# A change to a kernel

A Trainium2 kernel in Tile. Each change is traced through the code before it is run; then its result is given, and at the end why.

## The inputs

From the reference program:

~~~python
D_MODEL = 1024
BATCH = 1
SEQ = 512
DEPTH = 2
HEAD_DIM = 64
ROT_DIM = HEAD_DIM // 4
ROPE_THETA = 500000.0
DIFF_HEADS = 4
DIFF_VDIM = 2 * HEAD_DIM
DIFF_QK_WIDTH = DIFF_HEADS * 2 * HEAD_DIM
DIFF_V_WIDTH = DIFF_HEADS * DIFF_VDIM
DIL_HEADS = 8
DIL_WIDTH = DIL_HEADS * HEAD_DIM
DIL_PATTERNS = ((128, 1), (512, 4), (2048, 16))
RNN_WIDTH = D_MODEL
LRU_BLOCKS = 16
LRU_BLOCK = RNN_WIDTH // LRU_BLOCKS
LRU_C = 8.0
CONV_WIDTH = 4
N_BRANCHES = 3
Q_BLOCK = 128
MEM_TOKENS = 256
XATTN_HEADS = 4
XATTN_HEAD_DIM = D_MODEL // XATTN_HEADS
FFN_HIDDEN = -(-8 * D_MODEL // (3 * 256)) * 256
DEEPNORM_ALPHA = (2 * DEPTH) ** 0.25
DEEPNORM_BETA = (8 * DEPTH) ** -0.25
LN_EPS = 1e-5
IN_SPLITS = (DIFF_QK_WIDTH, DIFF_QK_WIDTH, DIFF_V_WIDTH, RNN_WIDTH, RNN_WIDTH,
             DIL_WIDTH, DIL_WIDTH, DIL_WIDTH, N_BRANCHES * D_MODEL)
IN_WIDTH = sum(IN_SPLITS)
kernel_name = "hybrid_diffattn_rglru_dilated_deepnorm"
_drawn_inputs = setup_inputs
def setup_inputs(seed: int = 0) -> dict:
    key = jax.random.key(seed)
    ks = iter(jax.random.split(key, 32))
    nrm = lambda shape, scale: jax.random.normal(next(ks), shape, jnp.float32) * scale
    L, D = DEPTH, D_MODEL
    u = jax.random.uniform(next(ks), (L, RNN_WIDTH), jnp.float32, minval=0.9, maxval=0.999)
    p = u ** (1.0 / LRU_C)
    lru_lambda = jnp.log(p) - jnp.log1p(-p)
    return {
        "x": nrm((BATCH, SEQ, D), 1.0),
        "mem": nrm((BATCH, MEM_TOKENS, D), 1.0),
        "w_in": nrm((L, D, IN_WIDTH), D ** -0.5),
        "lam_qk": nrm((L, 4, HEAD_DIM), 0.1),
        "diff_subln": 1.0 + nrm((L, DIFF_VDIM), 0.05),
        "conv_w": nrm((L, CONV_WIDTH, RNN_WIDTH), CONV_WIDTH ** -0.5),
        "conv_b": nrm((L, RNN_WIDTH), 0.01),
        "gate_w": nrm((L, 2, LRU_BLOCKS, LRU_BLOCK, LRU_BLOCK), LRU_BLOCK ** -0.5),
        "gate_b": nrm((L, 2, RNN_WIDTH), 0.01),
        "lru_lambda": lru_lambda,
        "w_br_a": nrm((L, DIFF_V_WIDTH, D), DIFF_V_WIDTH ** -0.5),
        "w_br_b": nrm((L, RNN_WIDTH, D), RNN_WIDTH ** -0.5),
        "w_br_c": nrm((L, DIL_WIDTH, D), DIL_WIDTH ** -0.5),
        "w_out": nrm((L, D, D), D ** -0.5 * DEEPNORM_BETA),
        "ln1_g": 1.0 + nrm((L, D), 0.02),
        "ln1_b": nrm((L, D), 0.02),
        "xq": nrm((L, D, D), D ** -0.5),
        "xkv": nrm((L, D, 2 * D), D ** -0.5),
        "xo": nrm((L, D, D), D ** -0.5 * DEEPNORM_BETA),
        "ln2_g": 1.0 + nrm((L, D), 0.02),
        "ln2_b": nrm((L, D), 0.02),
        "w_up": nrm((L, D, 2 * FFN_HIDDEN), D ** -0.5),
        "w_down": nrm((L, FFN_HIDDEN, D), FFN_HIDDEN ** -0.5 * DEEPNORM_BETA),
        "ln3_g": 1.0 + nrm((L, D), 0.02),
        "ln3_b": nrm((L, D), 0.02),
    }
def setup_inputs(seed=0):
    import zlib
    import numpy as np
    out = dict(_drawn_inputs(seed))
    spreads = {}
    factors = {'diff_subln': 5.267, 'conv_b': 6.954, 'gate_b': 64.0}
    for name, (base, spread) in spreads.items():
        noise = np.random.default_rng([zlib.crc32(name.encode()), seed]).standard_normal(out[name].shape)
        drawn = base * np.exp(spread * noise) if base else spread * noise
        out[name] = __import__('jax').numpy.asarray(drawn.astype(out[name].dtype))
    for name, factor in factors.items():
        out[name] = (out[name] * factor).astype(out[name].dtype)
    return out
~~~

## The kernel

This version passes the check below.

~~~python
import math
from contextlib import ExitStack
import numpy as np
import concourse.bass as bass
import concourse.tile as tile
from concourse import mybir
from concourse.masks import make_identity
from concourse._compat import with_exitstack
F32 = mybir.dt.float32
F32R = mybir.dt.float32r
AF = mybir.ActivationFunctionType
ALU = mybir.AluOpType
AX = mybir.AxisListType
P = 128
D = 1024
S = 512
L = 2
MEM = 256
HID = 2816
NT = S // P
KT = D // P
ALPHA = (2 * L) ** 0.25
LN_EPS = 1e-5
COEF = 0.5 / ALPHA
EPS_LN = LN_EPS / (ALPHA * ALPHA)
GROUPS = ((0, 12), (12, 10))
OFF_AQ, OFF_AK, OFF_AV, OFF_RX, OFF_RG, OFF_CQ, OFF_CK, OFF_CV, OFF_GL = (
    0, 512, 1024, 1536, 2560, 3584, 4096, 4608, 5120)
NEG = -1.0e30
NCOLS = 65
class Step:
    def __init__(self, kind, chunks, **kw):
        self.kind = kind
        self.chunks = chunks
        self.act = None
        self.post = None
        self.pre = None
        self.need = ()
        self.pairs = 3
        self.__dict__.update(kw)
def make_program():
    chunks, steps = [], []
    def ch(name, l, k0, nk, c0, nc_):
        chunks.append((name, l, k0, nk, c0, nc_))
        return len(chunks) - 1
    def tile_step(name, l, c0, act, post, n0=0, n1=S, **kw):
        c = ch(name, l, 0, KT, c0, P)
        st = Step("a", [c], act=act, post=post, nk=KT, ncol=P, off=0, n0=n0, n1=n1, **kw)
        steps.append(st)
        return st
    def group(name, l, k0, nk, c0, act, post, pairs, tokens=NT, needs=None, pre=None):
        cs = [ch(name, l, k0 + 2 * k, 2, c0, 512) for k in range(nk // 2)]
        for t in range(tokens):
            st = Step("b", cs, act=act, post=post + (t,), t=t, pairs=pairs)
            if needs:
                st.need = tuple(n.format(t=t) for n in needs)
            if pre and t == 0:
                st.pre = pre
            steps.append(st)
    for l in range(L):
        def a_heads(h0, h1):
            for h in range(h0, h1):
                tile_step("w_in", l, OFF_AQ + P * h, "x", ("rope", l, "A", h, 0), pairs=6)
                tile_step("w_in", l, OFF_AK + P * h, "x", ("rope", l, "A", h, 1), pairs=6)
        if l == 0:
            a_heads(0, 2)
            group("w_in", l, 0, KT, OFF_AV, "x", ("v", l, "A"), 6)
            a_heads(2, 4)
        else:
            group("w_in", l, 0, KT, OFF_AV, "x", ("v", l, "A"), 6,
                  needs=("x%d_3_{t}" % (l - 1),))
            a_heads(0, 4)
        group("w_in", l, 0, KT, OFF_CV, "x", ("v", l, "C"), 6)
        for u in range(4):
            tile_step("w_in", l, OFF_CQ + P * u, "x", ("rope", l, "C", u, 0))
            tile_step("w_in", l, OFF_CK + P * u, "x", ("rope", l, "C", u, 1))
        def branch(name, l, br, need):
            for n in range(0, KT, 2):
                if br == "C" and n == 0:
                    continue
                gates(l, br, n)
                if br == "C" and n == 2:
                    project(name, l, br, 0, need)
                project(name, l, br, n, need)
        def gates(l, br, n):
            for m in (n, n + 1):
                tile_step("w_in", l, OFF_GL + {"A": 0, "B": D, "C": 2 * D}[br] + P * m, "x",
                          ("gate", l, br, m))
        def project(name, l, br, n, need):
            c = ch(name, l, 0, 4, P * n, 2 * P)
            for m in (0, 1):
                st = Step("a", [c], act="o" + br, post=("merge", l, br, n + m), nk=4, ncol=2 * P,
                          off=P * m, n0=0, n1=S, need=(need,))
                steps.append(st)
        branch("w_br_a", l, "A", "oA%d" % l)
        gates(l, "C", 0)
        branch("w_br_c", l, "C", "oC%d" % l)
        for n in range(KT):
            st = tile_step("w_in", l, OFF_RX + P * n, "x", ("rx", l, n))
            if n == 0:
                st.pre = ("gw", l)
            tile_step("w_in", l, OFF_RG + P * n, "x", ("rg", l, n))
        for n in range(KT):
            tile_step("w_in", l, OFF_GL + D + P * n, "x", ("gate", l, "B", n))
        for n in range(KT):
            tile_step("w_br_b", l, P * n, "oB", ("merge", l, "B", n), need=("oB%d" % l,))
        for h in range(2):
            group("w_out", l, 0, KT, 512 * h, "m", ("ln", l, 1, h), 5,
                  pre=("mem", l) if h == 0 else None, needs=("m%d" % l,))
        for kt in range(KT):
            tile_step("xkv", l, P * kt, "mem", ("memk", l, kt), n0=0, n1=MEM, pairs=5)
        group("xkv", l, 0, KT, D, "mem", ("memv", l, 0), 6, tokens=2)
        for kt in range(KT):
            tile_step("xq", l, P * kt, "x", ("xq", l, kt), pairs=5,
                      need=tuple("x%d_1_%d" % (l, t) for t in range(NT)))
        group("xkv", l, 0, KT, D + 512, "mem", ("memv", l, 1), 6, tokens=2)
        for h in range(2):
            group("xo", l, 0, KT, 512 * h, "ox", ("ln", l, 2, h), 6,
                  needs=("ox%d_{t}" % l,))
        for gi, (j0, nj) in enumerate(GROUPS):
            if gi == 0:
                cs = [ch("w_up", l, 0, KT, HID * (i % 2) + P * (i // 2), P) for i in range(4)]
                for hf in range(2):
                    for i in range(4):
                        steps.append(Step(
                            "a", [cs[i]], act="x", nk=KT, ncol=P, off=0,
                            n0=256 * hf, n1=256 * hf + 256, bank="up%d" % i,
                            post=("up", l, i // 2, i % 2) if hf else None, pairs=6,
                            need=("x%d_2_%d" % (l, 2 * hf), "x%d_2_%d" % (l, 2 * hf + 1))))
            for j in range(j0 + (2 if gi == 0 else 0), j0 + nj):
                tile_step("w_up", l, P * j, "x", ("up", l, j, 0), pairs=6)
                tile_step("w_up", l, HID + P * j, "x", ("up", l, j, 1), pairs=6)
            for h in range(2):
                group("w_down", l, j0, nj, 512 * h, "h",
                      ("ln", l, 3, h) if gi else ("acc", l, h), 7)
    return chunks, steps
@with_exitstack
def kernel_body(
    ctx: ExitStack,
    tc: tile.TileContext,
    x_in: bass.AP,
    xT_in: bass.AP,
    memT_in: bass.AP,
    wts: bass.AP,
    cols_in: bass.AP,
    gw_in: bass.AP,
    lam_in: bass.AP,
    lnp_in: bass.AP,
    tabs_in: bass.AP,
    out: bass.AP,
):
    nc = tc.nc
    chunks, steps = make_program()
    NCH = len(chunks)
    cp = ctx.enter_context(tc.tile_pool(name="cp", bufs=1))
    big = ctx.enter_context(tc.tile_pool(name="big", bufs=1))
    psp = ctx.enter_context(tc.tile_pool(name="psp", bufs=1, space=bass.MemoryType.PSUM))
    ctx.enter_context(tc.manual_schedule())
    count = [0]
    def nm(s):
        count[0] += 1
        return "%s_%d" % (s, count[0])
    def a4(s, shape, dt=F32):
        return big.tile([P] + shape, dt, tag="a4", name=nm(s), bufs=38)
    def t2(s, width=S):
        return big.tile([P, width], F32, tag="t2", name=nm(s), bufs=14)
    def small(s):
        return big.tile([P, 16], F32, tag="sm", name=nm(s), bufs=24)
    def bank(s="ps"):
        return psp.tile([P, 512], F32, tag="bank", name=nm(s), bufs=8)
    def f(ap):
        return ap.bitcast(F32)
    V, A, G, T = nc.vector, nc.scalar, nc.gpsimd, nc.tensor
    def const(s, shape):
        return cp.tile([P] + shape, F32, tag=s, name=s)
    x_res = [const("x%d" % t, [D]) for t in range(NT)]
    tabs = const("tabs", [4, S])
    ropeC, ropeS, maskA, maskC = (tabs[:, i, :] for i in range(4))
    ident = const("ident", [P])
    cols = const("cols", [L, NCOLS])
    hb = const("hb", [L, 16])
    sp4 = const("sp4", [L, KT])
    nsp4 = const("nsp4", [L, KT])
    gain = const("gain", [L])
    neglam = const("neglam", [L])
    expo = const("expo", [1])
    def conv_w(l, k, n):
        return cols[:, l, k * 8 + n:k * 8 + n + 1]
    def conv_b(l, n):
        return cols[:, l, 32 + n:33 + n]
    last_use = [0] * NCH
    first_use = [None] * NCH
    for s, st in enumerate(steps):
        for c in st.chunks:
            last_use[c] = s
            if first_use[c] is None:
                first_use[c] = s
    raws, hi, lo = {}, {}, {}
    ptr = {"raw": 0, "split": 0}
    RAW_AHEAD = 3
    def load_raw():
        c = ptr["raw"]
        if c >= NCH:
            return
        raws[c] = a4("raw", [1024])
        nc.sync.dma_start(raws[c], wts[c])
        ptr["raw"] += 1
    def split_chunk(s):
        c = ptr["split"]
        while ptr["raw"] <= c:
            load_raw()
        h, lw, raw = a4("whi", [1024], F32R), a4("wlo", [1024], F32R), raws.pop(c)
        A.copy(h, raw)
        if steps[s].kind == "b" and steps[s].post[0] == "ln":
            G.tensor_tensor(lw, raw, f(h), ALU.subtract)
        else:
            V.tensor_tensor(lw, raw, f(h), ALU.subtract)
        hi[c], lo[c] = h, lw
        ptr["split"] += 1
    def refill(s, pairs, limit):
        n = 0
        while ptr["split"] < NCH and n < limit:
            done = sum(1 for c in hi if last_use[c] <= s)
            if len(hi) - done >= pairs:
                break
            split_chunk(min(s, len(steps) - 1))
            n += 1
        for c in [c for c in hi if last_use[c] <= s]:
            del hi[c], lo[c]
        while ptr["raw"] < min(NCH, ptr["split"] + RAW_AHEAD):
            load_raw()
    acts = {}
    done = {}
    active, queue = [], []
    def mark(k):
        done[k] = done.get(k, 0) + 1
    goals = {}
    for l in range(L):
        goals["oA%d" % l] = goals["oC%d" % l] = 16
        goals["oB%d" % l] = KT
        goals["m%d" % l] = KT
        for t in range(NT):
            goals["ox%d_%d" % (l, t)] = 4
    def met(k):
        return done.get(k, 0) >= goals.get(k, 1)
    def step_side(g):
        try:
            next(g)
            return True
        except StopIteration:
            return False
    def advance():
        for g in list(active):
            if not step_side(g):
                active.remove(g)
        if queue:
            g = queue.pop(0)
            if step_side(g):
                active.append(g)
    def new_act(name, n):
        acts[name] = [(a4(name + "h", [2, S], F32R), a4(name + "l", [2, S], F32R))
                      for _ in range((n + 1) // 2)]
        return acts[name]
    def act_of(name, kt):
        h, lw = acts[name][kt // 2]
        return h[:, kt % 2, :], lw[:, kt % 2, :]
    def attn_a(l, h, i, qk):
        w = (i + 1) * P
        st = small("st")
        pr = [t2("pr"), t2("pr")]
        for c in range(2):
            sc = bank("sc")
            T.matmul(sc[:, :w], qk[64 * c:64 * c + 64, 0, i * P:(i + 1) * P],
                     qk[64 * c:64 * c + 64, 1, :w], start=True, stop=True)
            V.tensor_tensor_reduce(pr[c][:, :w], sc[:, :w], maskA[:, (3 - i) * P:], -0.125, -NEG,
                                   ALU.add, ALU.min, st[:, c:c + 1])
        for c in range(2):
            A.activation(pr[c][:, :w], pr[c][:, :w], AF.Exp, scale=-1.0, bias=st[:, c:c + 1],
                         accum_out=st[:, 2 + c:3 + c])
        V.reciprocal(st[:, 4:6], st[:, 2:4])
        V.tensor_scalar(st[:, 6:7], st[:, 5:6], neglam[:, l:l + 1], None, ALU.mult)
        V.tensor_scalar(pr[0][:, :w], pr[0][:, :w], st[:, 4:5], None, ALU.mult)
        V.scalar_tensor_tensor(pr[0][:, :w], pr[1][:, :w], st[:, 6:7], pr[0][:, :w],
                               ALU.mult, ALU.add)
        yield
        tp = bank("tp")
        for j in range(i + 1):
            T.transpose(tp[:, j * P:(j + 1) * P], pr[0][:, j * P:(j + 1) * P], ident)
        wT = t2("wT")
        A.copy(wT[:, :w], tp[:, :w])
        yield
        o = bank("o")
        for j in range(i + 1):
            T.matmul(o[:, :P], wT[:, j * P:(j + 1) * P], acts["vA"][j][:, h * P:(h + 1) * P],
                     start=(j == 0), stop=(j == i))
        on = t2("on")
        A.activation(on[:, P:2 * P], o[:, :P], AF.Square, scale=1.0 / math.sqrt(P),
                     accum_out=st[:, 7:8])
        V.tensor_scalar(st[:, 8:9], st[:, 7:8], LN_EPS, None, ALU.add)
        G.tensor_tensor(st[:, 9:10], st[:, 8:9], expo, ALU.pow)
        V.tensor_scalar(on[:, :P], o[:, :P], st[:, 9:10], None, ALU.mult)
        yield
        ot = bank("ot")
        T.transpose(ot[:, :P], on[:, :P], ident)
        dh, dl = (a[:, i * P:(i + 1) * P] for a in act_of("oA", h))
        A.activation(dh, ot[:, :P], AF.Copy, scale=gain[:, l:l + 1])
        V.scalar_tensor_tensor(dl, ot[:, :P], gain[:, l:l + 1], f(dh), ALU.mult, ALU.subtract)
        mark("oA%d" % l)
    def attn_c(l, u, i, qk):
        w = (i + 1) * P
        st = small("st")
        pr = [t2("pr"), t2("pr")]
        for c in range(2):
            sc = bank("sc")
            T.matmul(sc[:, :w], qk[64 * c:64 * c + 64, 0, i * P:(i + 1) * P],
                     qk[64 * c:64 * c + 64, 1, :w], start=True, stop=True)
            V.tensor_tensor_reduce(pr[c][:, :w], sc[:, :w], maskC[:, (3 - i) * P:], -0.125, -NEG,
                                   ALU.add, ALU.min, st[:, c:c + 1])
        for c in range(2):
            A.activation(pr[c][:, :w], pr[c][:, :w], AF.Exp, scale=-1.0, bias=st[:, c:c + 1],
                         accum_out=st[:, 2 + c:3 + c])
        V.reciprocal(st[:, 4:6], st[:, 2:4])
        for c in range(2):
            V.tensor_scalar(pr[c][:, :w], pr[c][:, :w], st[:, 4 + c:5 + c], None, ALU.mult)
        yield
        wT = [t2("wT"), t2("wT")]
        for c in range(2):
            tp = bank("tp")
            for j in range(i + 1):
                T.transpose(tp[:, j * P:(j + 1) * P], pr[c][:, j * P:(j + 1) * P], ident)
            A.copy(wT[c][:, :w], tp[:, :w])
        yield
        o = bank("o")
        for c in range(2):
            for j in range(i + 1):
                T.matmul(o[64 * c:64 * c + 64, :P],
                         acts["vC"][j][:, (2 * u + c) * 64:(2 * u + c + 1) * 64],
                         wT[c][:, j * P:(j + 1) * P], start=(j == 0), stop=(j == i))
        dh, dl = (a[:, i * P:(i + 1) * P] for a in act_of("oC", u))
        A.copy(dh, o[:, :P])
        V.tensor_tensor(dl, o[:, :P], f(dh), ALU.subtract)
        mark("oC%d" % l)
    def attn_x(l, h, i, q):
        st = small("st")
        sc = bank("sc")
        for k in range(2):
            T.matmul(sc[:, :MEM], q[:, k, i * P:(i + 1) * P],
                     acts["mk"][h // 2][:, 2 * (h % 2) + k, :], start=(k == 0), stop=(k == 1))
        pr = t2("pr")
        V.tensor_reduce(st[:, 0:1], sc[:, :MEM], axis=AX.X, op=ALU.max)
        V.tensor_scalar(st[:, 1:2], st[:, 0:1], -0.0625, None, ALU.mult)
        A.activation(pr[:, :MEM], sc[:, :MEM], AF.Exp, scale=0.0625, bias=st[:, 1:2],
                     accum_out=st[:, 2:3])
        V.reciprocal(st[:, 3:4], st[:, 2:3])
        V.tensor_scalar(pr[:, :MEM], pr[:, :MEM], st[:, 3:4], None, ALU.mult)
        yield
        tp = bank("tp")
        for j in range(2):
            T.transpose(tp[:, j * P:(j + 1) * P], pr[:, j * P:(j + 1) * P], ident)
        wT = t2("wT")
        A.copy(wT[:, :MEM], tp[:, :MEM])
        yield
        o = bank("o")
        for k in range(2):
            for j in range(2):
                T.matmul(o[:, k * P:(k + 1) * P],
                         acts["mv"][j][:, h * 256 + k * P:h * 256 + (k + 1) * P],
                         wT[:, j * P:(j + 1) * P], start=(j == 0), stop=(j == 1))
        oh, ol = acts["ox"][h]
        ov = o[:, :2 * P].rearrange("p (a b) -> p a b", a=2)
        A.copy(oh[:, :, i * P:(i + 1) * P], ov)
        V.tensor_tensor(ol[:, :, i * P:(i + 1) * P], ov, f(oh[:, :, i * P:(i + 1) * P]),
                        ALU.subtract)
        mark("ox%d_%d" % (l, i))
    lnst, lnp = {}, {}
    def ln_item(l, which, t, waits):
        st, xt = lnst.pop(t), x_res[t]
        gb, bb = lnp["g"], lnp["b"]
        V.bn_aggr(st[:, 12:14], st[:, 0:12])
        V.tensor_scalar(st[:, 14:15], st[:, 13:14], EPS_LN, None, ALU.add)
        G.tensor_tensor(st[:, 15:16], st[:, 14:15], expo, ALU.pow)
        V.scalar_tensor_tensor(xt, xt, st[:, 12:13], gb, ALU.subtract, ALU.mult)
        V.scalar_tensor_tensor(xt, xt, st[:, 15:16], bb, ALU.mult, ALU.add)
        if l == L - 1 and which == 3:
            nc.sync.dma_start(out[t * P:(t + 1) * P, :], xt)
            return
        for _ in range(waits):
            yield
        if t == 0:
            new_act("x", KT)
        for q in range(2):
            tp = bank("tp")
            for k in range(4):
                T.transpose(tp[:, k * P:(k + 1) * P],
                            xt[:, (4 * q + k) * P:(4 * q + k + 1) * P], ident)
            for k in range(2):
                xh, xl = acts["x"][2 * q + k]
                src = tp[:, 2 * k * P:2 * (k + 1) * P].rearrange("p (a b) -> p a b", a=2)
                dh, dl = xh[:, :, t * P:(t + 1) * P], xl[:, :, t * P:(t + 1) * P]
                A.copy(dh, src)
                V.tensor_tensor(dl, src, f(dh), ALU.subtract)
        mark("x%d_%d_%d" % (l, which, t))
    bt = {}
    def b_item(l, n):
        xc = bt.pop(("xc", n))
        yield
        gwt = acts["gw"][n // 4]
        zr, zi = bank("zr"), bank("zi")
        T.matmul(zr, gwt[:, n % 4, 0, :], xc, start=True, stop=True)
        T.matmul(zi, gwt[:, n % 4, 1, :], xc, start=True, stop=True)
        tr, ti, a, m = t2("tr"), t2("ti"), t2("a"), t2("m")
        A.activation(tr, zr, AF.Tanh, scale=0.5, bias=hb[:, l, n:n + 1])
        A.activation(ti, zi, AF.Tanh, scale=0.5, bias=hb[:, l, 8 + n:9 + n])
        A.activation(a, tr, AF.Exp, scale=nsp4[:, l, n:n + 1], bias=nsp4[:, l, n:n + 1])
        A.activation(tr, tr, AF.Tanh, scale=sp4[:, l, n:n + 1], bias=sp4[:, l, n:n + 1])
        A.activation(m, a, AF.Square)
        V.scalar_tensor_tensor(m, m, 1.0, tr, ALU.add, ALU.mult)
        V.scalar_tensor_tensor(ti, ti, 1.0, xc, ALU.add, ALU.mult)
        A.activation(m, m, AF.Sqrt, scale=0.25)
        G.tensor_tensor(ti, ti, m, ALU.mult)
        yield
        V.tensor_tensor_scan(tr, a, ti, 0.0, ALU.mult, ALU.add)
        V.scalar_tensor_tensor(tr, bt.pop(("ge", n)), 0.5, tr, ALU.mult, ALU.mult)
        dh, dl = act_of("oB", n)
        A.copy(dh, tr)
        V.tensor_tensor(dl, tr, f(dh), ALU.subtract)
        mark("oB%d" % l)
    store = {}
    def post_rope(ps, l, br, h, which):
        key = (br, h)
        if which == 0:
            store[key] = a4("qk" + br, [2, S])
        dst = store[key][:, which, :]
        raw, sh = t2("raw"), t2("sh")
        A.copy(raw, ps)
        V.stream_shuffle(sh, ps, [(j + 8) % 16 if j < 16 else j for j in range(32)])
        G.tensor_tensor(raw, raw, ropeC, ALU.mult)
        V.tensor_tensor(sh, sh, ropeS, ALU.mult)
        V.tensor_tensor(dst, raw, sh, ALU.add)
        if which == 1:
            if br == "A":
                if h == 0:
                    new_act("oA", 4)
                make, name = attn_a, "vA"
            else:
                if h == 0:
                    new_act("oC", 4)
                make, name = attn_c, "vC"
            launch = [make(l, h, i, store[key]) for i in range(NT)]
            if br == "A" and done.get("vA%d" % l, 0) < NT:
                store.setdefault("waitA", []).extend(launch)
            else:
                queue.extend(launch)
    def post_v(ps, l, br, t):
        if t == 0:
            acts["v" + br] = []
        if t % 2 == 0:
            store["v"] = a4("v" + br, [2, S])
        d = store["v"][:, t % 2, :]
        acts["v" + br].append(d)
        A.copy(d, ps)
        mark("v%s%d" % (br, l))
        if t == NT - 1 and br == "A":
            queue.extend(store.pop("waitA", []))
    def post_gate(ps, l, br, n):
        if n % 2 == 0:
            store[("g", n // 2)] = a4("g", [2, S])
        A.activation(store[("g", n // 2)][:, n % 2, :], ps, AF.Tanh, scale=0.5)
    def post_merge(ps, l, br, n):
        g = store[("g", n // 2)][:, n % 2, :]
        if br == "A":
            if n % 2 == 0:
                store[("acc", n // 2)] = a4("acc", [2, S])
            V.scalar_tensor_tensor(store[("acc", n // 2)][:, n % 2, :], g, 1.0, ps,
                                   ALU.add, ALU.mult)
            return
        acc = store[("acc", n // 2)][:, n % 2, :]
        V.scalar_tensor_tensor(g, g, 1.0, ps, ALU.add, ALU.mult)
        V.tensor_tensor(acc, acc, g, ALU.add)
        if br == "B":
            if n == 0:
                acts["m"] = []
            if n % 2 == 0:
                acts["m"].append((a4("mh", [2, S], F32R), a4("ml", [2, S], F32R)))
            dh, dl = act_of("m", n)
            A.copy(dh, acc)
            V.tensor_tensor(dl, acc, f(dh), ALU.subtract)
            mark("m%d" % l)
    def post_rx(ps, l, n):
        if n == 0:
            acts["oB"] = []
        if n % 2 == 0:
            acts["oB"].append((a4("bh", [2, S], F32R), a4("bl", [2, S], F32R)))
        xp = t2("xp", S + 4)
        xc = t2("xc")
        V.memset(xp[:, 0:3], 0.0)
        A.copy(xp[:, 3:S + 3], ps)
        V.tensor_scalar(xc, xp[:, 0:S], conv_w(l, 0, n), conv_b(l, n), ALU.mult, ALU.add)
        for k in range(1, 4):
            V.scalar_tensor_tensor(xc, xp[:, k:k + S], conv_w(l, k, n), xc, ALU.mult, ALU.add)
        bt[("xc", n)] = xc
        g = b_item(l, n)
        next(g)
        active.append(g)
    def post_rg(ps, l, n):
        q, ge = t2("gq"), t2("ge")
        A.activation(q, ps, AF.Square)
        V.tensor_scalar(q, q, 0.044715, 1.0, ALU.mult, ALU.add)
        V.tensor_tensor(q, q, ps, ALU.mult)
        A.activation(q, q, AF.Tanh, scale=math.sqrt(2.0 / math.pi))
        V.scalar_tensor_tensor(ge, q, 1.0, ps, ALU.add, ALU.mult)
        bt[("ge", n)] = ge
    def post_ln(ps, l, which, half, t):
        if half == 0:
            lnst[t] = small("ln")
            if t == 0:
                load_lnp(l, which)
        xs = x_res[t][:, half * 512:(half + 1) * 512]
        co = {1: COEF, 2: 1.0 / ALPHA, 3: COEF}[which]
        V.scalar_tensor_tensor(xs, ps, co, xs, ALU.mult, ALU.add)
        V.bn_stats(lnst[t][:, 6 * half:6 * half + 6], xs)
        if half == 1:
            waits = 2 if which == 2 and t == NT - 1 else 1
            g = ln_item(l, which, t, waits)
            if step_side(g):
                active.append(g)
    def load_lnp(l, which):
        for i, k in enumerate("gb"):
            tl = a4("ln" + k, [1024])
            nc.sync.dma_start(tl, lnp_in[l, which - 1, i].partition_broadcast(P))
            lnp[k] = tl
    def post_acc(ps, l, half, t):
        xs = x_res[t][:, half * 512:(half + 1) * 512]
        V.scalar_tensor_tensor(xs, ps, COEF, xs, ALU.mult, ALU.add)
    def post_memk(ps, l, kt):
        if kt == 0:
            acts["mk"] = [a4("mk", [4, MEM]), a4("mk", [4, MEM])]
        A.copy(acts["mk"][kt // 4][:, kt % 4, :], ps[:, :MEM])
    def post_memv(ps, l, half, t):
        if half == 0 and t == 0:
            acts["mv"] = [a4("mv", [1024]), a4("mv", [1024])]
        A.copy(acts["mv"][t][:, 512 * half:512 * half + 512], ps)
        if half == 1 and t == 1:
            queue.extend(store.pop("waitX", []))
    def post_xq(ps, l, kt):
        h = kt // 2
        if kt == 0:
            new_act("ox", KT)
        if kt % 2 == 0:
            store["xq"] = a4("xq", [2, S])
        A.copy(store["xq"][:, kt % 2, :], ps)
        if kt % 2 == 1:
            items = [attn_x(l, h, i, store["xq"]) for i in range(NT)]
            if h < 2:
                queue.extend(items)
            else:
                store.setdefault("waitX", []).extend(items)
                if h == 3:
                    w = store["waitX"]
                    store["waitX"] = [w[k] for k in (0, 4, 1, 5, 2, 6, 3, 7)]
    def post_up(ps, l, j, which):
        if which == 0:
            g = t2("fg")
            A.activation(g, ps, AF.Tanh, scale=0.5)
            V.scalar_tensor_tensor(g, g, 1.0, ps, ALU.add, ALU.mult)
            store["fg", j] = g
            return
        g = store.pop(("fg", j))
        if j in (GROUPS[0][0], GROUPS[1][0]):
            acts["h"] = []
            store["j0"] = j
        if (j - store["j0"]) % 2 == 0:
            acts["h"].append((a4("hh", [2, S], F32R), a4("hl", [2, S], F32R)))
        dh, dl = act_of("h", j - store["j0"])
        V.tensor_tensor(g, g, ps, ALU.mult)
        A.copy(dh, g)
        V.tensor_tensor(dl, g, f(dh), ALU.subtract)
    POST = {"rope": post_rope, "v": post_v, "gate": post_gate, "merge": post_merge, "rx": post_rx,
            "rg": post_rg, "ln": post_ln, "acc": post_acc, "memk": post_memk, "memv": post_memv,
            "xq": post_xq, "up": post_up}
    def split_act(pairs, raws_):
        for (h, lw), r in zip(pairs, raws_):
            A.copy(h, r)
            V.tensor_tensor(lw, r, f(h), ALU.subtract)
    def pre_mem(l):
        rs = []
        acts["mem"] = []
        for q in range(2):
            r = a4("mraw", [4, MEM])
            nc.sync.dma_start(r, memT_in[:, 4 * q:4 * q + 4, :])
            h, lw = a4("mh", [4, MEM], F32R), a4("ml", [4, MEM], F32R)
            A.copy(h, r)
            V.tensor_tensor(lw, r, f(h), ALU.subtract)
            acts["mem"].append((h, lw))
    def pre_gw(l):
        acts["gw"] = []
        for q in range(2):
            g = a4("gw", [4, 2, P])
            nc.sync.dma_start(g, gw_in[l, :, 4 * q:4 * q + 4])
            acts["gw"].append(g)
    PRE = {"mem": pre_mem, "gw": pre_gw}
    banks = {}
    def emit_main(st):
        if st.kind == "a":
            key = getattr(st, "bank", None)
            if key is None:
                ps = bank("ps")
            else:
                if key not in banks:
                    banks[key] = bank("ps")
                ps = banks[key]
                if st.post:
                    del banks[key]
            c = st.chunks[0]
            for kt in range(st.nk):
                if st.act == "mem":
                    mh, ml = acts["mem"][kt // 4]
                    xh, xl = mh[:, kt % 4, :], ml[:, kt % 4, :]
                else:
                    xh, xl = act_of(st.act, kt)
                o = kt * st.ncol + st.off
                wh, wl = hi[c][:, o:o + P], lo[c][:, o:o + P]
                xh, xl = xh[:, st.n0:st.n1], xl[:, st.n0:st.n1]
                pv = ps[:, st.n0:st.n1]
                T.matmul(pv, wh, xh, start=(kt == 0), stop=False)
                T.matmul(pv, wh, xl, start=False, stop=False)
                T.matmul(pv, wl, xh, start=False, stop=(kt == st.nk - 1))
            return ps
        ps = bank("ps")
        n = 2 * len(st.chunks)
        for i in range(n):
            c = st.chunks[i // 2]
            if st.act == "mem":
                mh, ml = acts["mem"][i // 4]
                xh, xl = mh[:, i % 4, :], ml[:, i % 4, :]
            else:
                xh, xl = act_of(st.act, i)
            xh, xl = xh[:, st.t * P:(st.t + 1) * P], xl[:, st.t * P:(st.t + 1) * P]
            o = 512 * (i % 2)
            wh, wl = hi[c][:, o:o + 512], lo[c][:, o:o + 512]
            T.matmul(ps, xh, wh, start=(i == 0), stop=False)
            T.matmul(ps, xh, wl, start=False, stop=False)
            T.matmul(ps, xl, wh, start=False, stop=(i == n - 1))
        return ps
    load_raw()
    xr = []
    for q in range(4):
        r = a4("xr", [2, S])
        nc.sync.dma_start(r, xT_in[:, 2 * q:2 * q + 2, :])
        xr.append(r)
    load_raw()
    nc.sync.dma_start(tabs, tabs_in)
    new_act("x", KT)
    h0, l0, r0 = a4("whi", [1024], F32R), a4("wlo", [1024], F32R), raws.pop(0)
    A.copy(h0, r0)
    V.tensor_tensor(l0, r0, f(h0), ALU.subtract)
    hi[0], lo[0] = h0, l0
    ptr["split"] = 1
    split_act(acts["x"], xr)
    make_identity(nc, ident)
    V.memset(expo, -0.5)
    def setup_params():
        nc.sync.dma_start(cols, cols_in.rearrange("l p c -> p l c"))
        lq = t2("lq")
        nc.sync.dma_start(lq, lam_in.partition_broadcast(P))
        for t in range(NT):
            nc.sync.dma_start(x_res[t], x_in[t * P:(t + 1) * P, :])
        for l in range(L):
            A.activation(hb[:, l, :], cols[:, l, 40:56], AF.Copy, scale=0.5)
            li = 0.8 - 0.6 * math.exp(-0.3 * l)
            V.tensor_scalar(gain[:, l:l + 1], cols[:, l, 64:65], 1.0 - li, None, ALU.mult)
        s1, e, z, acc = small("s1"), small("e"), small("z"), small("acc")
        pr = t2("lp")
        for l in range(L):
            o = l * 256
            V.tensor_tensor(pr[:, o:o + 64], lq[:, o:o + 64], lq[:, o + 64:o + 128], ALU.mult)
            V.tensor_tensor(pr[:, o + 64:o + 128], lq[:, o + 128:o + 192], lq[:, o + 192:o + 256],
                            ALU.mult)
            V.tensor_reduce(s1[:, 2 * l:2 * l + 2],
                            pr[:, o:o + 128].rearrange("p (a b) -> p a b", a=2),
                            axis=AX.X, op=ALU.add)
        A.activation(s1[:, 4:8], s1[:, 0:4], AF.Exp)
        for l in range(L):
            li = 0.8 - 0.6 * math.exp(-0.3 * l)
            V.scalar_tensor_tensor(neglam[:, l:l + 1], s1[:, 5 + 2 * l:6 + 2 * l], -li,
                                   s1[:, 4 + 2 * l:5 + 2 * l], ALU.add, ALU.subtract)
        lam = cols[:, :, 56:64]
        zz, ee, aa = (t.rearrange("p (l n) -> p l n", l=2) for t in (z, e, acc))
        V.tensor_scalar(zz, lam, -1.0, None, ALU.mult)
        V.tensor_tensor(aa, zz, lam, ALU.max)
        A.activation(e, acc, AF.Exp, scale=-1.0)
        V.tensor_scalar(acc, e, 2.0, None, ALU.add)
        V.reciprocal(acc, acc)
        V.tensor_tensor(e, e, acc, ALU.mult)
        V.tensor_tensor(s1, e, e, ALU.mult)
        V.tensor_scalar(acc, s1, 1.0 / 21.0, None, ALU.mult)
        for k in range(9, 0, -1):
            V.scalar_tensor_tensor(acc, acc, 1.0 / (2 * k + 1), s1, ALU.add, ALU.mult)
        V.scalar_tensor_tensor(acc, acc, 1.0, e, ALU.add, ALU.mult)
        V.tensor_scalar(z, z, 0.0, 4.0, ALU.max, ALU.mult)
        fl = sp4.rearrange("p l n -> p (l n)")
        V.scalar_tensor_tensor(fl, acc, 8.0, z, ALU.mult, ALU.add)
        V.tensor_scalar(nsp4.rearrange("p l n -> p (l n)"), fl, -1.0, None, ALU.mult)
    prev = None
    refill(-1, 2, 1)
    for s, st in enumerate(steps):
        if prev is not None and prev[0].post:
            POST[prev[0].post[0]](prev[1], *prev[0].post[1:])
        if s == 1:
            setup_params()
        if st.pre:
            PRE[st.pre[0]](*st.pre[1:])
        advance()
        while not all(met(k) for k in st.need):
            assert active or queue, (s, st.need)
            advance()
        need = max(st.chunks) + 1
        while ptr["split"] < need:
            split_chunk(s)
        prev = (st, emit_main(st))
        refill(s, st.pairs, 2)
    POST[prev[0].post[0]](prev[1], *prev[0].post[1:])
    while active or queue:
        advance()
_INS = ["x_in", "xT_in", "memT_in", "wts", "cols_in", "gw_in", "lam_in", "lnp_in", "tabs_in"]
def _tables():
    pos = np.arange(S, dtype=np.float32)
    half = 8
    inv = np.power(np.float32(500000.0), (-2.0 * np.arange(half, dtype=np.float32) / 16).astype(np.float32))
    ang = (pos[None, :] * inv[:, None].astype(np.float32)).astype(np.float32)
    cos, sin = np.cos(ang), np.sin(ang)
    tabs = np.zeros((P, 4, S), np.float32)
    tabs[:, 0, :] = 1.0
    for b in (0, 64):
        tabs[b:b + 8, 0], tabs[b + 8:b + 16, 0] = cos, cos
        tabs[b:b + 8, 1], tabs[b + 8:b + 16, 1] = -sin, sin
    d = 384 + np.arange(P)[:, None] - np.arange(S)[None, :]
    tabs[:, 2] = np.where(d >= 0, 0.0, NEG)
    c = ((d >= 0) & (d <= 128)).astype(int) + ((d >= 0) & (d % 4 == 0)) + ((d >= 0) & (d % 16 == 0))
    tabs[:, 3] = np.where(c > 0, 8.0 * np.log(np.maximum(c, 1)), NEG)
    return tabs
def _layout(inp):
    inp = {k: np.asarray(v) for k, v in inp.items()}
    chunks, _ = make_program()
    wts = np.empty((len(chunks), P, 1024), np.float32)
    for i, (name, l, k0, nk, c0, ncol) in enumerate(chunks):
        w = inp[name][l][k0 * P:(k0 + nk) * P, c0:c0 + ncol]
        wts[i] = w.reshape(nk, P, ncol).transpose(1, 0, 2).reshape(P, 1024)
    x = inp["x"].reshape(S, D)
    xT = x.T.reshape(KT, P, S).transpose(1, 0, 2)
    memT = inp["mem"].reshape(MEM, D).T.reshape(KT, P, MEM).transpose(1, 0, 2)
    cols = np.zeros((L, P, NCOLS), np.float32)
    gw = np.zeros((L, P, KT, 2, P), np.float32)
    lnp = np.empty((L, 3, 2, D), np.float32)
    for l in range(L):
        for k in range(4):
            cols[l, :, k * 8:(k + 1) * 8] = inp["conv_w"][l, k].reshape(8, P).T
        cols[l, :, 32:40] = inp["conv_b"][l].reshape(8, P).T
        for g in range(2):
            cols[l, :, 40 + 8 * g:48 + 8 * g] = inp["gate_b"][l, g].reshape(8, P).T
            for n in range(16):
                o = 64 * (n % 2)
                gw[l, o:o + 64, n // 2, g, o:o + 64] = inp["gate_w"][l, g, n]
        cols[l, :, 56:64] = inp["lru_lambda"][l].reshape(8, P).T
        cols[l, :, 64] = inp["diff_subln"][l]
        for i in range(3):
            lnp[l, i, 0] = inp["ln%d_g" % (i + 1)][l]
            lnp[l, i, 1] = inp["ln%d_b" % (i + 1)][l]
    return {"x_in": x, "xT_in": xT, "memT_in": memT, "wts": wts, "cols_in": cols, "gw_in": gw,
            "lam_in": inp["lam_qk"].reshape(-1), "lnp_in": lnp, "tabs_in": _tables()}
def kernel(**inputs):
    import concourse.bacc as _bacc
    from concourse.bass_utils import run_bass_kernel_spmd as _run
    laid = _layout(inputs)
    nc = _bacc.Bacc("TRN2", target_bir_lowering=False, num_devices=1)
    arrays, args = {}, []
    for name in _INS:
        a = np.ascontiguousarray(laid[name])
        arrays[f"in_{name}_dram"] = a
        args.append(nc.dram_tensor(f"in_{name}_dram", a.shape, F32, kind="ExternalInput").ap())
    args.append(nc.dram_tensor("out_0_dram", (S, D), F32, kind="ExternalOutput").ap())
    with tile.TileContext(nc) as tc:
        kernel_body(tc, *args)
    r = _run(nc, [arrays], core_ids=[0])
    return np.asarray(r.results[0]["out_0_dram"]).reshape(1, S, D)
~~~

## The check

Each version is built for the chip and then run in the instruction-level simulator with its race detector on. The run must end, and the outputs must be finite and agree with the reference within bounds. A version can fail by a data race, a semaphore race, a deadlock, NaN or inf, wrong values, a read of memory that it has not written, or a refusal by the build. The simulator fills memory that was never written with NaN and refuses most reads of bytes that still belong to an earlier tile. Tile gives a tile its slot at its first write; tiles of one tag take their slots in the order in which the code first writes them, while other ready work may be reordered; a deadlock over slots is found when the kernel is built. The race detector takes semaphore waits and drains, with what follows from them, as order. Queue order serves between TensorE's matmuls and transposes, except in the row-tile case below; on another engine it does not order a compute instruction's write after an earlier compute instruction's read, whatever the distance. It also counts as data races, when nothing orders them, two engines on one PSUM bank and 32-partition quadrant, reads included; two matmuls from different row tiles of one tiling mode into one bank and quadrant; and two Pool instructions in which different Q7 cores both read or both write the same 16 partitions, the cores being counted from each operand's start partition. A wait on an engine's compute instruction covers its earlier compute instructions. Most reads of SBUF or PSUM bytes last written under another tensor's name are refused, padding included.

## Change 1, to the kernel above

~~~diff
--- before.py
+++ after.py
@@ -111,9 +111,9 @@
             tile_step("xkv", l, P * kt, "mem", ("memk", l, kt), n0=0, n1=MEM, pairs=5)
         group("xkv", l, 0, KT, D, "mem", ("memv", l, 0), 6, tokens=2)
         for kt in range(KT):
-            tile_step("xq", l, P * kt, "x", ("xq", l, kt), pairs=5,
+            tile_step("xq", l, P * kt, "x", ("xq", l, kt), pairs=4,
                       need=tuple("x%d_1_%d" % (l, t) for t in range(NT)))
-        group("xkv", l, 0, KT, D + 512, "mem", ("memv", l, 1), 6, tokens=2)
+        group("xkv", l, 0, KT, D + 512, "mem", ("memv", l, 1), 5, tokens=2)
         for h in range(2):
             group("xo", l, 0, KT, 512 * h, "ox", ("ln", l, 2, h), 6,
                   needs=("ox%d_{t}" % l,))
@@ -161,9 +161,9 @@
         count[0] += 1
         return "%s_%d" % (s, count[0])
     def a4(s, shape, dt=F32):
-        return big.tile([P] + shape, dt, tag="a4", name=nm(s), bufs=38)
+        return big.tile([P] + shape, dt, tag="a4", name=nm(s), bufs=37)
     def t2(s, width=S):
-        return big.tile([P, width], F32, tag="t2", name=nm(s), bufs=14)
+        return big.tile([P, width], F32, tag="t2", name=nm(s), bufs=16)
     def small(s):
         return big.tile([P, 16], F32, tag="sm", name=nm(s), bufs=24)
     def bank(s="ps"):
@@ -231,7 +231,7 @@
             load_raw()
     acts = {}
     done = {}
-    active, queue = [], []
+    active, queue, fresh = [], [], []
     def mark(k):
         done[k] = done.get(k, 0) + 1
     goals = {}
@@ -253,10 +253,13 @@
         for g in list(active):
             if not step_side(g):
                 active.remove(g)
-        if queue:
-            g = queue.pop(0)
-            if step_side(g):
-                active.append(g)
+        for _ in range(2 if queue and queue[0][0] == "x" else 1):
+            if queue:
+                g = queue.pop(0)[1]
+                if step_side(g):
+                    active.append(g)
+        active.extend(fresh)
+        fresh.clear()
     def new_act(name, n):
         acts[name] = [(a4(name + "h", [2, S], F32R), a4(name + "l", [2, S], F32R))
                       for _ in range((n + 1) // 2)]
@@ -408,23 +411,38 @@
         zr, zi = bank("zr"), bank("zi")
         T.matmul(zr, gwt[:, n % 4, 0, :], xc, start=True, stop=True)
         T.matmul(zi, gwt[:, n % 4, 1, :], xc, start=True, stop=True)
-        tr, ti, a, m = t2("tr"), t2("ti"), t2("a"), t2("m")
+        tr, ti = t2("tr"), t2("ti")
         A.activation(tr, zr, AF.Tanh, scale=0.5, bias=hb[:, l, n:n + 1])
         A.activation(ti, zi, AF.Tanh, scale=0.5, bias=hb[:, l, 8 + n:9 + n])
+        yield
+        if n % 2 == 0:
+            bt["m"] = a4("m", [2, S])
+        mp = bt["m"]
+        a, m = t2("a"), mp[:, n % 2, :]
         A.activation(a, tr, AF.Exp, scale=nsp4[:, l, n:n + 1], bias=nsp4[:, l, n:n + 1])
         A.activation(tr, tr, AF.Tanh, scale=sp4[:, l, n:n + 1], bias=sp4[:, l, n:n + 1])
         A.activation(m, a, AF.Square)
+        V.scalar_tensor_tensor(ti, ti, 1.0, xc, ALU.add, ALU.mult)
+        yield
         V.scalar_tensor_tensor(m, m, 1.0, tr, ALU.add, ALU.mult)
-        V.scalar_tensor_tensor(ti, ti, 1.0, xc, ALU.add, ALU.mult)
-        A.activation(m, m, AF.Sqrt, scale=0.25)
-        G.tensor_tensor(ti, ti, m, ALU.mult)
-        yield
-        V.tensor_tensor_scan(tr, a, ti, 0.0, ALU.mult, ALU.add)
-        V.scalar_tensor_tensor(tr, bt.pop(("ge", n)), 0.5, tr, ALU.mult, ALU.mult)
-        dh, dl = act_of("oB", n)
-        A.copy(dh, tr)
-        V.tensor_tensor(dl, tr, f(dh), ALU.subtract)
-        mark("oB%d" % l)
+        bt[("s", n)] = (a, ti, m)
+        if n % 2 == 0:
+            return
+        yield
+        A.activation(mp, mp, AF.Sqrt, scale=0.25)
+        yield
+        for k in (n - 1, n):
+            a, ti, m = bt[("s", k)]
+            G.tensor_tensor(ti, ti, m, ALU.mult)
+        yield
+        for k in (n - 1, n):
+            a, ti, m = bt.pop(("s", k))
+            V.tensor_tensor_scan(m, a, ti, 0.0, ALU.mult, ALU.add)
+            V.scalar_tensor_tensor(m, bt.pop(("ge", k)), 0.5, m, ALU.mult, ALU.mult)
+            dh, dl = act_of("oB", k)
+            A.copy(dh, m)
+            V.tensor_tensor(dl, m, f(dh), ALU.subtract)
+            mark("oB%d" % l)
     store = {}
     def post_rope(ps, l, br, h, which):
         key = (br, h)
@@ -446,7 +464,7 @@
                 if h == 0:
                     new_act("oC", 4)
                 make, name = attn_c, "vC"
-            launch = [make(l, h, i, store[key]) for i in range(NT)]
+            launch = [(br, make(l, h, i, store[key])) for i in range(NT)]
             if br == "A" and done.get("vA%d" % l, 0) < NT:
                 store.setdefault("waitA", []).extend(launch)
             else:
@@ -491,17 +509,15 @@
             acts["oB"] = []
         if n % 2 == 0:
             acts["oB"].append((a4("bh", [2, S], F32R), a4("bl", [2, S], F32R)))
-        xp = t2("xp", S + 4)
         xc = t2("xc")
-        V.memset(xp[:, 0:3], 0.0)
-        A.copy(xp[:, 3:S + 3], ps)
-        V.tensor_scalar(xc, xp[:, 0:S], conv_w(l, 0, n), conv_b(l, n), ALU.mult, ALU.add)
-        for k in range(1, 4):
-            V.scalar_tensor_tensor(xc, xp[:, k:k + S], conv_w(l, k, n), xc, ALU.mult, ALU.add)
+        V.tensor_scalar(xc, ps, conv_w(l, 3, n), conv_b(l, n), ALU.mult, ALU.add)
+        for k in range(2, -1, -1):
+            V.scalar_tensor_tensor(xc[:, 3 - k:], ps[:, :S - 3 + k], conv_w(l, k, n), xc[:, 3 - k:],
+                                   ALU.mult, ALU.add)
         bt[("xc", n)] = xc
         g = b_item(l, n)
         next(g)
-        active.append(g)
+        fresh.append(g)
     def post_rg(ps, l, n):
         q, ge = t2("gq"), t2("ge")
         A.activation(q, ps, AF.Square)
@@ -523,7 +539,7 @@
             waits = 2 if which == 2 and t == NT - 1 else 1
             g = ln_item(l, which, t, waits)
             if step_side(g):
-                active.append(g)
+                fresh.append(g)
     def load_lnp(l, which):
         for i, k in enumerate("gb"):
             tl = a4("ln" + k, [1024])
@@ -541,6 +557,7 @@
             acts["mv"] = [a4("mv", [1024]), a4("mv", [1024])]
         A.copy(acts["mv"][t][:, 512 * half:512 * half + 512], ps)
         if half == 1 and t == 1:
+            mark("vx%d" % l)
             queue.extend(store.pop("waitX", []))
     def post_xq(ps, l, kt):
         h = kt // 2
@@ -550,14 +567,11 @@
             store["xq"] = a4("xq", [2, S])
         A.copy(store["xq"][:, kt % 2, :], ps)
         if kt % 2 == 1:
-            items = [attn_x(l, h, i, store["xq"]) for i in range(NT)]
-            if h < 2:
+            items = [("x", attn_x(l, h, i, store["xq"])) for i in range(NT)]
+            if h < 2 or "vx%d" % l in done:
                 queue.extend(items)
             else:
                 store.setdefault("waitX", []).extend(items)
-                if h == 3:
-                    w = store["waitX"]
-                    store["waitX"] = [w[k] for k in (0, 4, 1, 5, 2, 6, 3, 7)]
     def post_up(ps, l, j, which):
         if which == 0:
             g = t2("fg")
@@ -704,6 +718,8 @@
     prev = None
     refill(-1, 2, 1)
     for s, st in enumerate(steps):
+        if s:
+            refill(s - 1, steps[s - 1].pairs, 2)
         if prev is not None and prev[0].post:
             POST[prev[0].post[0]](prev[1], *prev[0].post[1:])
         if s == 1:
@@ -712,15 +728,14 @@
             PRE[st.pre[0]](*st.pre[1:])
         advance()
         while not all(met(k) for k in st.need):
-            assert active or queue, (s, st.need)
+            assert active or queue or fresh, (s, st.need)
             advance()
         need = max(st.chunks) + 1
         while ptr["split"] < need:
             split_chunk(s)
         prev = (st, emit_main(st))
-        refill(s, st.pairs, 2)
     POST[prev[0].post[0]](prev[1], *prev[0].post[1:])
-    while active or queue:
+    while active or queue or fresh:
         advance()
 _INS = ["x_in", "xT_in", "memT_in", "wts", "cols_in", "gw_in", "lam_in", "lnp_in", "tabs_in"]
 def _tables():
~~~

### Trace

1. The diff in order:
- `xq` steps go to pairs=4, second `memv` group to 5: fewer `whi`/`wlo` tiles.
- `a4` goes from 38 to 37 slots, `t2` from 14 to 16.
- `fresh` is a new list. `advance` pops tuples, two if the head is "x", and merges `fresh` last.
- `b_item` is cut into more segments. `m` moves to an `a4` [2, S] tile shared by two n, with one Sqrt per pair, and the scan writes `m`.
- `post_rx` drops `xp` and convolves from the PSUM bank.
- `post_ln` appends to `fresh`. `mark("vx")` is added and the `waitX` reorder goes.
- `refill` moves to the head of the next iteration.

2. Space. Before: 38*4096 + 14*2064 = 155648 + 28896 = 184544 B, before padding of the 516-column `xp` slot. After: 37*4096 + 16*2048 = 151552 + 32768 = 184320 B. It shrinks, so it fits.

3. Does the moved `refill` change the order? Formerly it ended iteration s with `refill(s, st.pairs, 2)`. Now iteration s+1 opens with `refill(s - 1, steps[s - 1].pairs, 2)` in its own index, ahead of POST. Nothing stood between the two places. Only the call after the last step is lost, and by then every chunk is split. The order is identical.

4. Convolution. Old: xc[t] = sum over k of w_k * x[t-3+k]. New: k=3 writes all 512 columns from `ps`. k=2 adds `ps[:, :511]` into `xc[:, 1:]`, k=1 510 columns into `xc[:, 2:]`, k=0 509 into `xc[:, 3:]`. Widths match and the missing history counts as zero. Each VectorE instruction has one PSUM tensor input; the Trainium skill's PSUM page allows at most one. `xc` is read and written at identical addresses. No unwritten byte is read.

5. `b_item` timing, with rx n at step 2n and rg n at 2n+1. `xc` is written at 2n+1 and the generator joins `active` after that advance. Gate matmuls with `tr`, `ti` come at 2n+2, `a` and `m` at 2n+3, `(m+1)*tr` at 2n+4. Odd n continues: Sqrt at 2n+5, GpSimd multiply at 2n+6, scans at 2n+7.
For n=0,1 both halves of `m` are written by steps 3 and 5 and multiplied by 4 and 6, and Sqrt over `mp` is at 7. Could `bt["m"]` be replaced too soon? Item 2 sets it at 7, while item 1 fetched it at 5 and keeps `mp`. For n=7 the scans land at 21, the sixth gate step, before `need=oB`. `ge` of n is written at 2n+2, earlier than its pop. `("s", n-1)` exists from 2n+2. The arithmetic equals the old form: the scan's output tile differs, and the old value of `m` was already consumed by the GpSimd multiply. Tile derives the cross-engine waits from these accesses.

6. `t2` slots. Fullest moment, step 9 after `xc4`: a, ti, ge for n=0 and 1 (6), a, ti, ge for n=2 (3), xc, tr, ti, ge for n=3 (4), xc4 (1): 14. Item 1 advances first and frees six before `a3` is written. Step 8 reaches 13 with `gq3`. Attention leaves nothing here, since branch C required `oC` = 16. That is below 16. In attention, pr, wT, on, raw and sh stay under ten.

7. `a4` slots, the real question: does any point in emission order have more than 37 tiles with uses to come? A split with raws three ahead costs at most 2*pairs + 3.
- Attention, layer 0, step 15: x 8, weights 15, vA 2, vC 2, qk 3, oA 2 = 32. Near step 38: x 8, weights 9, vC 2, qk 1, oA 4, oC 4, acc 4, g 1 = 33.
- RG-LRU: x 8, acc 4, gw 2, weights 9, m 2, oB up to 8 = 33. Gate B end: x 8, acc 4, oB 8, g 4, weights 9 = 33. Merge B: x is dead; 27.
- `w_out`: weights 13, m 8, mem 4, ln 2, new x 8 = 35.
- `xq` last step: x 8, mem 4, mk 2, mv 2, weights 11, `xq` tiles of heads 2 and 3, ox of heads 0 and 1 (4) = 33.
- `xo`, second half: weights 15, ox 8, ln 2, x 8 = 33.

8. `w_down` first group: x 8 stays for later `w_up`, h 12, pairs 7 gives 14, raws 3: 37. Within a split, raw c is still live: 6 pairs (12) + new h, lw (2) + raws c..c+2 (3) = 17. The next raw loads only after raw c's last use, so again 17. The total is exactly 37.

9. `w_down` second group, layer 0: weights 17, h 10, lng/lnb 2, new x 8 = 37. The old x is dead after the last `w_up`. `fresh` delays the x write by one step, which does not add tiles. Layer 1's opening V group starts with h dead: about 27. Both peaks meet 37 and none passes it, so every first write waits only on earlier instructions.

10. `fresh` and needs. `acts["x"]` is replaced one step later at t=0. Could a main step see old x? `xq` needs all `x_1_t`, the first `w_up` steps need `x_2_t`, layer 1's V group needs `x0_3_t`; the `while` loop advances until they hold. Between them only `mem`, `ox` or `h` are read. Each `advance` merges `fresh`, so the loop progresses.

11. Queue tuples. `launch`, `items`, `waitA` and `waitX` all hold pairs, and the only consumer takes `pop(0)[1]`. Heads 0 and 1 read `mv` columns below 512, written by POST at the first `xq` step. Heads 2 and 3 wait in `waitX` until second-half `memv` t=1 has posted. `ox` goals of 4 per t are reached with h3's items.

12. PSUM banks. Every side segment reads its banks in that same segment. In the `up` steps four keyed banks, the current one and one or two `tp` stay within 8. `zr`, `zi`, and `ps` likewise. Two x items per advance run one after the other.

13. Pool operands all start at partition 0, so Q7 cores keep their own partitions. Operands of the new VectorE forms share quadrant 0.

14. Weighing: no order, value or shape fault appeared. The riskiest point is the `a4` pool at exactly 37, closed by `if len(hi) - done >= pairs` together with `RAW_AHEAD = 3`. The riskiest new access is the paired Sqrt over `mp`, closed by the even item's `m` multiply being emitted three steps sooner. The forecast is that the version will pass.

Verdict before the run: it passes the check (chance of passing: 87 in 100).

### Result

The version passed the check.

## Why change 1 passed

A near version deadlocked:

~~~text
DeadlockException: Deadlock detected!
Tile wlo_1278_6957 (needed by I-6959, InstTensorTensor from kernel.py::217) is waiting for a slot of tag 'a4' of pool 'big' (bufs=34); all of that tag's slots are held by hh_1171_6204, hh_1189_6340, hh_1209_6478, hh_1229_6616, hh_1249_6754, hh_1269_6892, hl_1172_6205, hl_1190_6341, hl_1210_6479, hl_1230_6617, hl_1250_6755, hl_1270_6893, raw_1263_6856, raw_1268_6890, raw_1274_6926, whi_1252_6784, whi_1257_6818, whi_1261_6852, whi_1266_6886, whi_1272_6922, whi_1277_6956, wlo_1253_6785, wlo_1258_6819, wlo_1262_6853, wlo_1267_6887, wlo_1273_6923, xh_1130_5873, xh_1132_5875, xh_1134_5877, xh_1136_5 [cut]
[cut]
~~~

From that version to this one:

~~~diff
--- before.py
+++ after.py
@@ -112,7 +112,7 @@
         group("xkv", l, 0, KT, D, "mem", ("memv", l, 0), 6, tokens=2)
         for kt in range(KT):
-            tile_step("xq", l, P * kt, "x", ("xq", l, kt), pairs=5,
+            tile_step("xq", l, P * kt, "x", ("xq", l, kt), pairs=4,
                       need=tuple("x%d_1_%d" % (l, t) for t in range(NT)))
-        group("xkv", l, 0, KT, D + 512, "mem", ("memv", l, 1), 6, tokens=2)
+        group("xkv", l, 0, KT, D + 512, "mem", ("memv", l, 1), 5, tokens=2)
         for h in range(2):
             group("xo", l, 0, KT, 512 * h, "ox", ("ln", l, 2, h), 6,
@@ -162,7 +162,7 @@
         return "%s_%d" % (s, count[0])
     def a4(s, shape, dt=F32):
-        return big.tile([P] + shape, dt, tag="a4", name=nm(s), bufs=34)
+        return big.tile([P] + shape, dt, tag="a4", name=nm(s), bufs=37)
     def t2(s, width=S):
-        return big.tile([P, width], F32, tag="t2", name=nm(s), bufs=22)
+        return big.tile([P, width], F32, tag="t2", name=nm(s), bufs=16)
     def small(s):
         return big.tile([P, 16], F32, tag="sm", name=nm(s), bufs=24)
~~~

The tightest place is the `a4` pool during the first `w_down` group. There `x` (8 tiles) must survive for later `w_up` steps and `h` holds 12. With pairs 7, `refill` allows 7 `whi`/`wlo` pairs (14) beside 3 raws. Inside the last split the count is also 17: 12 + 2 new + 3 raws with raw c still unread. The total is 37, and `bufs=37` holds exactly that. The second group in layer 0 reaches 37 too: 17 + `h` 10 + `lng`/`lnb` 2 + new `x` 8.

The near version had `bufs=34` and the same `w_down` pairs. Its message lists 6 `hh`, 6 `hl`, 3 raws, 6 `whi` and 5 `wlo`, which is 26, and then four `xh` before it is cut, which makes 30. The remaining 34 - 30 = 4 are likely the four `xl`. The sixth pair's `wlo` is the 35th tile. It is written before the `w_down` matmuls that would release `h` or weights, so no slot can come free. The deciding rule is in the message: a first write waits for a slot of its tag while all are held.

The bytes came from `t2`: 34 x 4096 + 22 x 2048 and 37 x 4096 + 16 x 2048 are both 184320. The trace's fullest `t2` moment, 14 tiles, recounts correctly and fits 16. The lower `xq` and `memv` pairs are not where the message stops; whether they were needed at 37 is not run.

On a chip. No chip run of this version is shown, and a pass in the simulator leaves that open.

The trace in hindsight. The forecast was right, and steps 8 and 9 decided it: both totals of 37 recount correctly, and the near message confirms `h` 12 and three raws.

Step 10, "only `mem`, `ox` or `h` are read", is false: the new `x` is created by token 0's `ln_item` in the second `w_out` half, two steps after that token's matmuls, and the tokens still to come in that half read `m`. Its conclusion stands, since none of them reads `x`.

Step 12, "four keyed banks, the current one", is false: in those eight `w_up` steps the current bank is one of the four, so the count is four plus `tp`.

Step 7's totals of 32, 33, 27, 35 and 33 recount correctly. The pass settles the doubts on slots, at the build, and those on the late `fresh` items and on the PSUM convolution, in the simulator only.

To carry over. When a change trades slots between two tags, count each tag's simultaneously live tiles at its peak, including a half-finished split with its raw still unread. Here that meant the `w_down` groups with `x` or `h` held for later steps.
